# A change to a kernel

A Trainium2 kernel in raw Bass. Each change is traced through the code before it is run; then its result is given, and at the end why.

## The inputs

From the reference program:

~~~python
D_MODEL = 1024
BATCH = 1
SEQ = 256
DEPTH = 2
N_A_LAYERS = DEPTH // 2
N_B_LAYERS = DEPTH - N_A_LAYERS
EPS = 1e-6
D_FF = 2816
FFN_RES = 0.5
HGRN_HEADS = 8
HGRN_EXPAND = 128
HGRN_F_DIM = HGRN_HEADS * HGRN_EXPAND
HGRN_V_HEAD = D_MODEL // HGRN_HEADS
HGRN_CHUNK = 64
HGRN_IN_DIM = 2 * HGRN_F_DIM + 2 * D_MODEL
DIFF_HEADS = 8
DIFF_HEAD_DIM = D_MODEL // (2 * DIFF_HEADS)
DIFF_V_DIM = 2 * DIFF_HEAD_DIM
DIFF_Q_DIM = 2 * DIFF_HEADS * DIFF_HEAD_DIM
DIFF_KV_DIM = 2 * DIFF_HEADS * DIFF_HEAD_DIM + DIFF_HEADS * DIFF_V_DIM
Q_BLOCK = 128
N_BUCKETS = 32
MAX_DISTANCE = 128
kernel_name = "yoco_hgrn2_diffattn_macaron"
_drawn_inputs = setup_inputs
def setup_inputs(seed: int = 0) -> dict:
    key = jax.random.key(seed)
    ks = jax.random.split(key, 16)
    f32 = jnp.float32
    def nrm(k, shape, fan_in):
        return jax.random.normal(k, shape, f32) * fan_in ** -0.5
    def gain(k, shape):
        return 1.0 + 0.02 * jax.random.normal(k, shape, f32)
    return {
        "x": jax.random.normal(ks[0], (BATCH, SEQ, D_MODEL), f32),
        "norm_w": gain(ks[1], (DEPTH, 3, D_MODEL)),
        "ffn_w_in": nrm(ks[2], (DEPTH, 2, D_MODEL, 2 * D_FF), D_MODEL),
        "ffn_w_out": nrm(ks[3], (DEPTH, 2, D_FF, D_MODEL), D_FF),
        "hgrn_w_in": nrm(ks[4], (N_A_LAYERS, D_MODEL, HGRN_IN_DIM), D_MODEL),
        "hgrn_lower_bounds": 0.1 * jax.random.normal(ks[5], (DEPTH, HGRN_F_DIM), f32),
        "hgrn_gnorm_w": gain(ks[6], (N_A_LAYERS, HGRN_V_HEAD)),
        "hgrn_w_out": nrm(ks[7], (N_A_LAYERS, D_MODEL, D_MODEL), D_MODEL),
        "kv_norm_w": gain(ks[8], (D_MODEL,)),
        "w_kv": nrm(ks[9], (D_MODEL, DIFF_KV_DIM), D_MODEL),
        "rel_bias": 0.5 * jax.random.normal(ks[10], (N_BUCKETS, DIFF_HEADS), f32),
        "diff_w_q": nrm(ks[11], (N_B_LAYERS, D_MODEL, DIFF_Q_DIM), D_MODEL),
        "diff_lambda": 0.1 * jax.random.normal(ks[12], (N_B_LAYERS, 4, DIFF_HEAD_DIM), f32),
        "diff_subln_w": gain(ks[13], (N_B_LAYERS, DIFF_V_DIM)),
        "diff_w_out": nrm(ks[14], (N_B_LAYERS, D_MODEL, D_MODEL), D_MODEL),
        "final_norm_w": gain(ks[15], (D_MODEL,)),
    }
def setup_inputs(seed=0):
    import zlib
    import numpy as np
    out = dict(_drawn_inputs(seed))
    spreads = {}
    factors = {'hgrn_lower_bounds': 6.85,
     'hgrn_gnorm_w': 4.164,
     'kv_norm_w': 4.4,
     'diff_subln_w': 5.939,
     'final_norm_w': 2.862}
    for name, (base, spread) in spreads.items():
        noise = np.random.default_rng([zlib.crc32(name.encode()), seed]).standard_normal(out[name].shape)
        drawn = base * np.exp(spread * noise) if base else spread * noise
        out[name] = __import__('jax').numpy.asarray(drawn.astype(out[name].dtype))
    for name, factor in factors.items():
        out[name] = (out[name] * factor).astype(out[name].dtype)
    return out
~~~

## The kernel

This version passes the check below. Parts that the changes do not touch are left out, as marked.

~~~python
import math
import concourse.bass as bass
import numpy as np
from concourse import mybir
from concourse.alu_op_type import AluOpType as ALU
F32 = mybir.dt.float32
F32R = mybir.dt.float32r
U32 = mybir.dt.uint32
ACT = mybir.ActivationFunctionType
AX_X = mybir.AxisListType.X
ds = bass.ds
P = 128
EPS = 1e-6
MASKED = -3.0e38
CHUNK = 64
# ... lines 16 to 19 left out
def shape_constants(T):
    ident = np.eye(P, dtype=np.float32)
# ... lines 22 to 31 left out
    return {"c_ident": ident, "c_causal": causal, "c_resets": np.ascontiguousarray(resets),
            "c_onehot": onehot}
def trunk(nc, x, norm_w, ffn_w_in, ffn_w_out, hgrn_w_in, hgrn_lower_bounds, hgrn_gnorm_w,
          hgrn_w_out, kv_norm_w, w_kv, rel_bias, diff_w_q, diff_lambda, diff_subln_w,
          diff_w_out, final_norm_w, c_ident, c_causal, c_resets, c_onehot, out):
    _, T, D = x.shape
    F = ffn_w_out.shape[2]
    H = rel_bias.shape[1]
    KD, KF, TB = D // P, F // P, T // P
    NP_IN = F // 256
    NP_OUT = D // 256
    HP = H // 2
    DH = diff_lambda.shape[2]
    LAMBDA_INIT = 0.8 - 0.6 * math.exp(-0.3 * 1)
    assert T == 256 and D == 1024 and KF == 22 and H == 8 and DH == 64
# ... lines 47 to 61 left out
    W_NORM = {0: 0, 1: KD, 2: 2 * KD, 3: 3 * KD, 4: 4 * KD, 5: 5 * KD, 6: 7 * KD}
    W_KV = 6 * KD
# ... lines 64 to 88 left out
    v_all, _ = place("v_all", [P, TB, D], F32)
# ... lines 90 to 92 left out
    ident, _ = place("ident", [P, P], F32)
# ... lines 94 to 108 left out
    sub_w = small[:, 60:61]
# ... lines 110 to 116 left out
    AX_, AY_ = at_hhi + 4 * KD * T, at_hlo + 4 * KD * T
    B2 = 4 * 512
    def scratch(name, shape, offset):
        return place(name, shape, F32, offset)[0]
    x_rows = scratch("x_rows", [P, TB, D], at_z)
    vec_rows = scratch("vec_rows", [P, P], at_z + 8192)
    lam_rows = scratch("lam_rows", [P, 4, DH], at_z + 8704)
    onehot = scratch("onehot", [N_BUCKETS, T], at_z + 9728)
    table = scratch("table", [N_BUCKETS, H], at_z + 10752)
    bias_rows = scratch("bias_rows", [H, T + P], at_z + 10784)
    lb_tmp = scratch("lb_tmp", [P, 4, 8], at_z + 12384)
    causal = scratch("causal", [P, P], at_w)
    resets = scratch("resets", [P, 2 * T], at_w + 512)
    hv = scratch("hv", [P, TB, 256], at_w + 512 + B2)
    hgate = scratch("hgate", [P, TB, 256], at_w + 512 + 2 * B2)
    kd_rows = scratch("kd_rows", [P, TB, 2, P], at_w + 512 + 3 * B2)
    a_T = scratch("a_T", [P, 2, TB, P], at_w + 512 + 4 * B2)
    state = scratch("state", [P, 2, 3, P], at_w + 512 + 5 * B2)
    fr, fg, kk, lg, bc, dm, dl, e0 = (
        scratch(n, [P, 2, T], at_z + j * B2) for j, n in enumerate(("fr", "fg", "kk", "lg", "bc", "dm", "dl", "e0")))
    e1, e2, e3, qr, sg, qq = (
        scratch(n, [P, 2, T], AX_ + j * B2) for j, n in enumerate(("e1", "e2", "e3", "qr", "sg", "qq")))
    qi, ki, kd, qe = (scratch(n, [P, 2, T], AY_ + j * B2) for j, n in enumerate(("qi", "ki", "kd", "qe")))
    o_sb = scratch("o_sb", [P, TB, 2, P], AY_ + 4 * B2)
    o_sq = scratch("o_sq", [P, TB, 2, P], AY_ + 5 * B2)
    bias = scratch("bias", [P, H, T], at_z)
    q_T = scratch("q_T", [P, 2 * HP, T], at_z + 8192)
# ... lines 144 to 149 stand in the diff
    banks = [nc.alloc_psum_tensor(f"bank{b}", [P, 512], F32) for b in range(8)]
    bias_dram = nc.dram_tensor("bias_scratch", [H, T + P], F32, kind="Internal")
    bias_wide = nc.dram_tensor("bias_wide", [P, H * (T + P)], F32, kind="Internal")
    def sem(name):
        return nc.alloc_semaphore(name)
    lot_landed = [sem(f"lot_landed{j}") for j in range(LOTS)]
    hi_split, lo_split, slab_used = sem("hi_split"), sem("lo_split"), sem("slab_used")
    x_landed = [sem(f"x_landed{j}") for j in range(2)]
    vec_landed = [sem("vec_landed_sp"), sem("vec_landed_act")]
    ident_landed, hg_landed = sem("ident_landed"), sem("hg_landed")
    tab_landed, lam_landed = sem("tab_landed"), sem("lam_landed")
    ones_set, neg_set, aT_zeroed, brow_set = sem("ones_set"), sem("neg_set"), sem("aT_zeroed"), sem("brow_set")
    x_turned, vec_turned, cols_ready = sem("x_turned"), sem("vec_turned"), sem("cols_ready")
    brow_done, brow_ready, bias_stored, bias_widened, bias_landed = (
        sem("brow_done"), sem("brow_ready"), sem("bias_stored"), sem("bias_widened"), sem("bias_landed"))
    lb_step, lb_exp, lam_dot, lam_exp, lam_step = (
        sem("lb_step"), sem("lb_exp"), sem("lam_dot"), sem("lam_exp"), sem("lam_step"))
    resid_act = sem("resid_act")
    even_done, half_ready, resid_ready = sem("even_done"), sem("half_ready"), sem("resid_ready")
    xh_ready, xl_ready, kxh_ready, kxl_ready = (
        sem("xh_ready"), sem("xl_ready"), sem("kxh_ready"), sem("kxl_ready"))
    sumsq_step, stat_done, ms_ready, rstd_ready, diag_ready, rb_done, rb_ready = (
        sem("sumsq_step"), sem("stat_done"), sem("ms_ready"), sem("rstd_ready"), sem("diag_ready"),
# ... lines 173 to 176 left out
        sem("fr_ready"), sem("fsig_ready"), sem("f_ready"), sem("lg_ready"), sem("bc_ready"), sem("d_ready"), sem("k_ready"))
    qr_ready, qsig_ready, q_ready = sem("qr_ready"), sem("qsig_ready"), sem("q_ready")
    e_ready, ki_ready, kqi_ready, qe_ready = sem("e_ready"), sem("ki_ready"), sem("kqi_ready"), sem("qe_ready")
    coreA_done, kdr_ready, aT_ready, coreB_done, st_ready = (
        sem("coreA_done"), sem("kdr_ready"), sem("aT_ready"), sem("coreB_done"), sem("st_ready"))
    hv_ready, gsig_ready, hgate_ready = sem("hv_ready"), sem("gsig_ready"), sem("hgate_ready")
    o_done, o_ready, osq_ready, oss_ready, oms_ready, ors_ready, on_step = (
        sem("o_done"), sem("o_ready"), sem("osq_ready"), sem("oss_ready"), sem("oms_ready"), sem("ors_ready"), sem("on_step"))
    oT_done, oh_ready, ol_ready = sem("oT_done"), sem("oh_ready"), sem("ol_ready")
    kv_ready, qT_ready = sem("kv_ready"), sem("qT_ready")
    sc_done, sc_ready, nmx_ready, exp_ready, rcp_ready, rl_ready, pr_ready, pT_done, pT_ready = (
        sem("sc_done"), sem("sc_ready"), sem("nmx_ready"), sem("exp_ready"), sem("rcp_ready"), sem("rl_ready"),
        sem("pr_ready"), sem("pT_done"), sem("pT_ready"))
    yw_ready, y_turned, y_stored = sem("yw_ready"), sem("y_turned"), sem("y_stored")
    y_ready = [sem(f"y_ready{tb}") for tb in range(TB)]
    def fh(pair):
        return 2 * (pair % 2), 2 * (pair % 2) + 1
    def u_of(head, c):
        j = (c // 2) * 2 + head
        return banks[6 + c % 2][:, j * P:(j + 1) * P]
    def out_bank(m, c):
        return ((0, 1, 2, 3, 5, 6, 4, 7), (0, 1, 2, 3, 4, 6, 5, 7))[m][c]
    def q_bank(j):
# ... lines 200 to 205 stand in the diff
    block.__enter__()
    @block.sync
    def _(sp):
        def lot(s, i, b, src):
            m = 2 * s + b
            kc = src.shape[1]
            if m >= LOTS:
                sp.wait_ge(lo_split, m - LOTS + 1 + 8 * i)
            sp.dma_start(raw[:, m % LOTS, 0:kc, :], src).then_inc(lot_landed[m % LOTS], 16)
        def slab(s, i, w, k_first, lots, col):
            for b, (k0, kc) in enumerate(lots):
                lot(s, i, b, w[:, k_first + k0:k_first + k0 + kc, ds(col, 256)])
        def ffn(base, l, j):
            win = ffn_w_in[l, j].rearrange("(k p) n -> p k n", p=P)
            wout = ffn_w_out[l, j].rearrange("(k p) n -> p k n", p=P)
            def pair(s, i, col):
                slab(s, i, win, 0, WHOLE, col)
                slab(s + 1, i, win, 0, WHOLE, col + F)
            start = 0
            if base == 0:
                pair(0, 0, 0)
                slab(2, 0, win, 0, WHOLE, 256)
                sp.dma_start(table[:], rel_bias).then_inc(tab_landed, 16)
# ... lines 229 to 277 left out
    def _(pe):
# ... lines 279 to 324 left out
        def tokens(s, i, bank, ahi, alo):
            for tb in range(TB):
# ... lines 327 to 338 left out
        def stat(r):
            pe.wait_ge(sumsq_step, (2 * KD - 1) * r - (r == 6))
            for tb in range(TB):
# ... lines 342 to 348 left out
        def bias_row():
            pe.wait_ge(tab_landed, 32)
            mm(banks[3][0:H, 0:T], table[:], onehot[:], start=True, stop=True).then_inc(brow_done, 1)
# ... lines 352 to 381 left out
            out_pair(sb, 0, 0, False)
            out_pair(sb + 4, 0, 2, False)
            out_pair(sb + 8, 0, 4, True)
            out_pair(sb + 12, 0, 6, True)
        def out_part(base, m, dp, g, k0, k1):
            o = banks[out_bank(m, 2 * dp + g)][:, 0:T]
            for k in range(k0, k1):
                if g == 0 and k % 4 == 0:
                    split_wait(base + dp, 0, k // 4)
                if g == 0:
                    pe.wait_ge(ol_ready, HP * m + k // 2 + 1)
                wc = slice(g * P, (g + 1) * P)
                ring = (base + dp) % RING
                ins = three(o, w_hi[:, ring, k, wc], w_lo[:, ring, k, wc], h_hi[:, k, :], h_lo[:, k, :],
                            k == 0, k == KD - 1)
            if k1 == KD:
                ins.then_inc(slab_used if g else even_done, 1)
        def mixer_out(base, m):
            for dp in range(NP_OUT):
                for g in range(2):
                    out_part(base, m, dp, g, KD - 2 if 2 * dp + g < (7, 6)[m] else 0, KD)
        def turn_out(m, p):
            pe.wait_ge(on_step, (2 * (p + 1) if m == 0 else 2 * HP + p + 1))
# ... lines 405 to 411 stand in the diff
            if c == 2:
                for q in range(2):
                    pe.wait_ge(vec_landed[q], 16 * 3)
                nc.tensor.transpose(banks[0][:, 0:NCOL], vec_rows[0:NCOL, :], ident[0:NCOL, 0:NCOL]).then_inc(vec_turned, 1)
            if c % 4 == 0:
                pe.wait_ge(x_landed[c // 4], 16)
            for tb in range(TB):
                ins = nc.tensor.transpose(banks[4 + c // 2][:, (c % 2) * T + tb * P:(c % 2) * T + (tb + 1) * P],
                                          x_rows[:, tb, c * P:(c + 1) * P], ident[:])
            if c % 2:
                ins.then_inc(x_turned, 1)
        pe.wait_ge(ones_set, 1)
        pe.wait_ge(cols_ready, 1)
        ffn(S_FFN1, 0, 0, 1, True)
        def core_a(i, after=True):
            pe.wait_ge(kqi_ready, i + 1)
            pe.wait_ge(ki_ready, i + 1)
            if after:
                pe.wait_ge(o_ready, i)
            for tb in range(TB):
                for head in range(2):
                    nc.tensor.transpose(banks[4][:, (2 * tb + head) * P:(2 * tb + head + 1) * P],
                                        kd[:, head, tb * P:(tb + 1) * P], ident[:])
            for head in range(2):
                for tb in range(TB):
                    t = slice(tb * P, (tb + 1) * P)
                    ins = mm(banks[5][:, (2 * head + tb) * P:(2 * head + tb + 1) * P], ki[:, head, t],
                             qi[:, head, t], start=True, stop=True)
            ins.then_inc(coreA_done, 1)
        def core_b(i):
            pe.wait_ge(kdr_ready, i + 1)
            pe.wait_ge(hv_ready, i + 1)
            for head in range(2):
                for c in range(3):
                    tok = slice(CHUNK * (c % 2), CHUNK * (c % 2) + CHUNK)
                    ins = mm(u_of(head, c), kd_rows[tok, c // 2, head, :],
                             hv[tok, c // 2, head * P:(head + 1) * P], start=True, stop=True)
            ins.then_inc(coreB_done, 1)
        def core_c(i):
# ... lines 451 to 453 left out
            for tb in range(TB):
                for head in range(2):
                    lo = (2 * tb + head) * P
                    ins = mm(banks[4][:, lo:lo + P], a_T[:, head, tb, :], hv[:, tb, head * P:(head + 1) * P],
                             start=True, stop=tb == 0)
                    for c in (2 * tb, 2 * tb + 1):
                        if c:
                            rows = slice(CHUNK * (c % 2), CHUNK * (c % 2) + CHUNK)
                            ins = mm(banks[4][rows, lo:lo + P], qe[:, head, c * CHUNK:(c + 1) * CHUNK],
                                     state[:, head, c - 1, :], start=False, stop=True, skip_group_check=tb == 0)
# ... lines 464 to 469 left out
        core_a(0, after=False)
# ... lines 471 to 520 left out
        def scores(h):
# ... lines 522 to 524 left out
            rows = slice(DH * (h % 2), DH * (h % 2) + DH)
            for m in range(2):
                bank = banks[2 * (h % 2) + m]
                n = m * HP + h // 2
                mm(bank[:, 0:P], q_T[rows, n, 0:P], k_T[rows, n, 0:P], start=True, stop=True)
                ins = mm(bank[:, P:NS], q_T[rows, n, P:T], k_T[rows, n, 0:T], start=True, stop=True)
            ins.then_inc(sc_done, 1)
        def turn_probs(h):
# ... lines 533 to 535 left out
            for j in range(3):
                ins = nc.tensor.transpose(banks[4][:, j * P:(j + 1) * P], pr[:, h % 2, j * P:(j + 1) * P], ident[:])
            ins.then_inc(pT_done, 1)
        def values(h):
# ... lines 540 to 550 left out
            ins = mm(o1, p_T[:, h % 2, 2 * P:NS], v_all[:, 1, vc], start=False, stop=True)
# ... lines 552 to 560 left out
        for h in range(H):
            if h + 2 < H:
# ... lines 563 to 568 left out
        pe.wait_ge(sc_ready, 4 * H)
        parts = [(dp, g) for dp in range(NP_OUT - 1) for g in range(2)]
        for k in range(0, KD - 2, 2):
            for j, (dp, g) in enumerate(parts):
# ... lines 573 to 575 left out
                if k == 0 and j == 1:
                    values(H - 1)
# ... lines 578 to 583 left out
        for c in range(KD):
            pe.wait_ge(yw_ready, c + 1)
            for tb in range(TB):
                bank = banks[2 * tb + c // 4]
                ins = nc.tensor.transpose(bank[:, (c % 4) * P:(c % 4 + 1) * P], y_w[:, c, tb * P:(tb + 1) * P], ident[:])
# ... lines 589 to 591 left out
    def _(act):
        A = nc.scalar.activation
        def split(s, i, lots):
            for b, (k0, kc) in enumerate(lots):
                split_lot(2 * s + b, i, k0, kc)
        def split_lot(m, i, k0, kc):
            s = m // 2
            act.wait_ge(lot_landed[m % LOTS], 16 * (m // LOTS + 1) + 16 * i)
            if m % 2 == 0 and s >= RING:
                act.wait_ge(slab_used, s - RING + 1 + 4 * i)
            A(w_hi[:, s % RING, k0:k0 + kc, :], raw[:, m % LOTS, 0:kc, :], ACT.Copy).then_inc(hi_split, 1)
        def x_high(r, c, i=0, f=1):
            act.wait_ge(resid_ready, 8 * r + c + 1 + f * i)
            cc = c + f * i
            if r == 3:
                A(kx_hi[:, ds(cc, 1), :], resid[:, ds(cc, 1), :], ACT.Copy,
                  scale=cols[:, ds(cc + W_KV, 1)]).then_inc(kxh_ready, 1)
            A(x_hi[:, ds(cc, 1), :], resid[:, ds(cc, 1), :], ACT.Copy,
              scale=cols[:, ds(cc + W_NORM[r], 1)]).then_inc(xh_ready, 1)
        def ffn(base, f, r_out):
            def pair(s, i, p, lots_g=WHOLE, lots_u=WHOLE):
                split(s + 4, i, lots_g)
                act.wait_ge(gate_scaled, NP_IN * f + p + 1 + 2 * i)
                A(gate_s[:, p % 2, :], gate_s[:, p % 2, :], ACT.Silu).then_inc(silu_ready, 1)
                split(s + 5, i, lots_u)
                act.wait_ge(hid_ready, NP_IN * f + p + 1 + 2 * i)
                A(h_hi[:, ds(2 * p + 4 * i, 2), :], gate_s[:, p % 2, :].rearrange("p (c t) -> p c t", c=2),
                  ACT.Copy).then_inc(hidh_ready, 1)
            pair(base, 0, 0)
            with act.Fori(0, 4) as i:
                pair(base + 2, i, 1)
                pair(base + 4, i, 2)
            pair(base + 18, 0, 9, QUARTERS[0][1], QUARTERS[1][1])
            pair(base + 20, 0, 10, QUARTERS[2][1], QUARTERS[3][1])
            sb = base + 2 * NP_IN
            def out_pair(s, i, dp, lots4):
                for q in range(3):
                    if lots4[q]:
                        split(s + 4 + q, i, lots4[q])
                for g in range(2):
                    if r_out < 6:
                        x_high(r_out, 2 * dp + g, i, 2)
                if lots4[3]:
                    split(s + 7, i, lots4[3])
            with act.Fori(0, NP_OUT - 1) as i:
                out_pair(sb, i, 0, [q[1] for q in QUARTERS])
            nxt = sb + 4 * NP_OUT
            out_pair(nxt - 4, 0, NP_OUT - 1, [WHOLE if nxt + q < S_END else None for q in range(4)])
        def mixer_out(base, r_out):
            for c in range(KD):
                x_high(r_out, c)
                if c == KD - 3:
# ... lines 644 to 652 stand in the diff
              scale=w).then_inc(oh_ready, 1)
        def x_first(c):
            A(x_hi[:, c, :], resid[:, c, :], ACT.Copy,
              scale=cols[:, c + W_NORM[0]:c + W_NORM[0] + 1]).then_inc(xh_ready, 1)
        def resid_chunks(j):
            act.wait_ge(x_turned, j + 1)
            for c in (2 * j, 2 * j + 1):
                A(resid[:, c, :], banks[4 + j][:, (c % 2) * T:(c % 2 + 1) * T], ACT.Copy).then_inc(resid_act, 1)
            for c in (2 * j, 2 * j + 1):
                act.wait_ge(resid_act, c // 4 * 2 + c % 2 + 1)
                x_first(c)
        act.dma_start(ident[:], c_ident).then_inc(ident_landed, 16)
        for v, row in VECTORS[1::2]:
            act.dma_start(vec_rows[row:row + v.shape[0], :], v).then_inc(vec_landed[1], 16)
        act.wait_ge(ones_set, 1)
        A(small[:, 61:62], ones[:, 0:1], ACT.Copy)
        act.wait_ge(cols_ready, 1)
        act.wait_ge(resid_ready, 2)
        x_first(0)
        act.wait_ge(resid_ready, 4)
        x_first(1)
        resid_chunks(1)
        split_lot(0, 0, 0, 4)
        act.wait_ge(resid_ready, 8)
        x_first(4)
        x_first(5)
        split_lot(1, 0, 4, 4)
        resid_chunks(3)
        split(1, 0, WHOLE)
        for tb in range(TB):
            ins = A(x_rows[:, tb, :], x_rows[:, tb, :], ACT.Square, accum_out=m_sq[:, tb:tb + 1])
        ins.then_inc(stat_done, 1)
        for s in range(2, 4):
            split(s, 0, WHOLE)
        act.wait_ge(lb_step, 2)
        A(lb_tmp[:, 2:4, :], lb_tmp[:, 0:2, :], ACT.Exp).then_inc(lb_exp, 1)
        act.wait_ge(lam_dot, 1)
        A(lam4[:, 2:4], lam4[:, 0:2], ACT.Exp).then_inc(lam_exp, 1)
        act.wait_ge(brow_ready, 1)
        act.wait_ge(brow_set, 1)
        act.dma_start(bias_dram[:, :], bias_rows[:]).then_inc(bias_stored, 16)
        ffn(S_FFN1, 0, 1)
        act.wait_ge(bias_stored, 16)
        act.dma_start(bias_wide[:, :], bias_dram.ap().rearrange("h r -> (h r)").partition_broadcast(P)
                      ).then_inc(bias_widened, 16)
        def head_pair(s, i, prev, first):
            n = i + (0 if first else prev + 1)
            split(s + 4, i, WHOLE)
            act.wait_ge(fr_ready, n + 1)
            A(fg[:], fr[:], ACT.Sigmoid).then_inc(fsig_ready, 1)
            split(s + 5, i, WHOLE)
            act.wait_ge(qr_ready, n + 1)
            A(sg[:], qr[:], ACT.Sigmoid).then_inc(qsig_ready, 1)
            act.wait_ge(f_ready, n + 1)
            A(lg[:], fg[:], ACT.Ln).then_inc(lg_ready, 1)
            act.wait_ge(d_ready, n + 1)
            A(e2[:], dm[:], ACT.Exp, scale=-1.0).then_inc(e_ready, 1)
            A(e3[:], dl[:], ACT.Exp).then_inc(e_ready, 1)
            A(e1[:], dm[:], ACT.Exp).then_inc(e_ready, 1)
            if not first:
# ... lines 713 to 719 stand in the diff
            if not first:
                act.wait_ge(on_step, 2 * (i + prev + 1))
            for tb in range(TB):
                ins = A(hgate[:, tb, :], banks[3][:, tb * 256:(tb + 1) * 256], ACT.Sigmoid, scale=r_col[:, tb:tb + 1])
            ins.then_inc(gsig_ready, 1)
            if not first:
                o_high(0, i + prev + 1, i + prev, cols[:, W_GN:W_GN + 1])
# ... lines 727 to 733 stand in the diff
        for j in range(8):
            split(S_KV + j + 4, 0, WHOLE)
        ffn(S_FFN3, 2, 4)
        act.wait_ge(bias_widened, 16)
        act.dma_start(bias[:], bass.AP(bias_wide, P - 1, [[H * (T + P) - 1, P], [T + P, H], [1, T]])
                      ).then_inc(bias_landed, 16)
        def exps(h):
            act.wait_ge(nmx_ready, h + 1)
            if h >= 2:
                act.wait_ge(rl_ready, h - 1)
            for m in range(2):
                for blk, (a, b) in enumerate(((0, P), (P, NS))):
                    j = 2 * m + blk
                    ins = A(sc[:, h % 2, m, a:b], sc[:, h % 2, m, a:b], ACT.Exp, bias=neg_mx(h)[:, j:j + 1],
                            accum_out=p_sum(h)[:, j:j + 1])
# ... lines 749 to 763 stand in the diff
        split(S_DIFF + 6, 0, WHOLE)
        exps(1)
        for h in range(H):
            act.wait_ge(pT_done, h + 1)
            A(p_T[:, h % 2, :], banks[4][:, 0:NS], ACT.Copy).then_inc(pT_ready, 1)
            if h + 2 < H:
# ... lines 770 to 778 stand in the diff
        act.wait_ge(rstd_ready, 7)
        for half in range(2):
            A(y_rows[:, 0, half * 512:(half + 1) * 512], banks[half][:], ACT.Copy, scale=r_col[:, 0:1]).then_inc(y_ready[0], 1)
    @block.vector
    def _(dve):
        V = nc.vector
        def split(s, i, lots):
            for b, (k0, kc) in enumerate(lots):
                split_lot(2 * s + b, i, k0, kc)
        def split_lot(m, i, k0, kc):
            s = m // 2
            dve.wait_ge(hi_split, m + 1 + 8 * i)
            V.tensor_tensor(w_lo[:, s % RING, k0:k0 + kc, :], raw[:, m % LOTS, 0:kc, :],
                            w_hi[:, s % RING, k0:k0 + kc, :].bitcast(F32), ALU.subtract).then_inc(lo_split, 1)
        def x_low(r, c, i=0, f=1):
            cc = c + f * i
            if r == 3:
                dve.wait_ge(kxh_ready, c + 1 + f * i)
                V.scalar_tensor_tensor(kx_lo[:, ds(cc, 1), :], resid[:, ds(cc, 1), :], cols[:, ds(cc + W_KV, 1)],
                                       kx_hi[:, ds(cc, 1), :].bitcast(F32), ALU.mult, ALU.subtract).then_inc(kxl_ready, 1)
            dve.wait_ge(xh_ready, 8 * r + c + 1 + f * i)
            V.scalar_tensor_tensor(x_lo[:, ds(cc, 1), :], resid[:, ds(cc, 1), :], cols[:, ds(cc + W_NORM[r], 1)],
                                   x_hi[:, ds(cc, 1), :].bitcast(F32), ALU.mult, ALU.subtract).then_inc(xl_ready, 1)
# ... lines 802 to 808 left out
        def diagonal(r):
            dve.wait_ge(rstd_ready, r + 1)
            for tb in range(TB):
                ins = V.tensor_scalar(diag[:, tb * P:(tb + 1) * P], ident[:], r_col[:, tb:tb + 1], None, ALU.mult)
# ... lines 813 to 861 left out
                    if ns < S_END:
                        split(ns, 0, lots)
                chunk(s, 2 * dp, 0, lambda: dve.wait_ge(even_done, NP_OUT * (r_out - 1) + dp + 1))
                chunk(s, 2 * dp + 1, 1, lambda: dve.wait_ge(slab_used, s + 4))
                if nxt[3][1] < S_END:
                    split(nxt[3][1], 0, nxt[3][2])
        def mixer_out(base, m, r_out):
            for c in range(KD):
                if c % 2 == 0:
                    dve.wait_ge(even_done, NP_OUT * (r_out - 1) + c // 2 + 1)
                else:
                    dve.wait_ge(slab_used, base + c // 2 + 1)
                V.tensor_tensor(resid[:, c, :], resid[:, c, :], banks[out_bank(m, c)][:, 0:T], ALU.add).then_inc(resid_ready, 1)
                if c not in (0, KD - 2):
                    x_low(r_out, c - 1)
                if c == KD - 3:
                    x_low(r_out, c)
                    split(base + RING, 0, WHOLE)
            x_low(r_out, KD - 1)
            for q in range(1, RING):
                split(base + RING + q, 0, WHOLE)
        def o_norm(n, gated):
            dve.wait_ge(osq_ready, n)
# ... lines 885 to 894 stand in the diff
                V.tensor_tensor(o_sb[:].rearrange("p b h e -> p b (h e)"), o_sb[:].rearrange("p b h e -> p b (h e)"),
                                hgate[:], ALU.mult).then_inc(on_step, 1)
        def o_low(m, n, p, w):
            dve.wait_ge(oh_ready, n)
            V.scalar_tensor_tensor(h_lo[:, ds(2 * p, 2), :], pair_ap(turn_bank(m)[:]), w,
                                   h_hi[:, ds(2 * p, 2), :].bitcast(F32), ALU.mult, ALU.subtract).then_inc(ol_ready, 1)
        def resid_chunks(j):
            dve.wait_ge(x_turned, j + 1)
            for c in (2 * j, 2 * j + 1):
                V.tensor_copy(resid[:, c, :], banks[4 + j][:, (c % 2) * T:(c % 2 + 1) * T]).then_inc(resid_ready, 2)
        resid_chunks(0)
        dve.wait_ge(vec_turned, 1)
        V.tensor_copy(cols[:], banks[0][:, 0:NCOL]).then_inc(cols_ready, 1)
        dve.wait_ge(cols_ready, 1)
        x_low(0, 0)
        x_low(0, 1)
        resid_chunks(2)
        x_low(0, 2)
        x_low(0, 3)
        split_lot(0, 0, 0, 4)
        x_low(0, 4)
        x_low(0, 5)
        split_lot(1, 0, 4, 4)
        x_low(0, 6)
        x_low(0, 7)
        ms(0)
        for s in range(1, 4):
            split(s, 0, WHOLE)
            if s == 1:
                diagonal(0)
                dve.wait_ge(brow_done, 1)
                V.tensor_copy(bias_rows[:, 0:T], banks[3][0:H, 0:T]).then_inc(brow_ready, 1)
        lbr = cols[:, W_LB:W_LB + 2 * KD].rearrange("p (l c) -> p l c", l=2)
        V.tensor_tensor(lb, lbr[:, 0, :], lbr[:, 1, :], ALU.max).then_inc(lb_step, 1)
        dve.wait_ge(lb_step, 1)
        V.tensor_tensor(lb_tmp[:, 0:2, :], lbr, lb.unsqueeze(1).to_broadcast([P, 2, KD]), ALU.subtract).then_inc(lb_step, 1)
        dve.wait_ge(lam_landed, 16)
        for j in range(2):
            ins = V.tensor_tensor_reduce(out=lam_rows[:, 2 * j, :], in0=lam_rows[:, 2 * j, :], in1=lam_rows[:, 2 * j + 1, :],
                                         scale=1.0, scalar=0.0, op0=ALU.mult, op1=ALU.add, accum_out=lam4[:, j:j + 1])
        ins.then_inc(lam_dot, 1)
        dve.wait_ge(lb_exp, 1)
        V.tensor_tensor(om_lb, lb_tmp[:, 2, :], lb_tmp[:, 3, :], ALU.add).then_inc(lb_step, 1)
        dve.wait_ge(lb_step, 3)
        V.reciprocal(lb, om_lb).then_inc(lb_step, 1)
        dve.wait_ge(lb_step, 4)
# ... lines 941 to 947 left out
        V.tensor_scalar(sub_w, cols[:, W_SUB:W_SUB + 1], 1.0 - LAMBDA_INIT, None, ALU.mult).then_inc(lam_step, 1)
# ... lines 949 to 961 left out
        def b_evac(n):
            dve.wait_ge(coreB_done, n + 1)
            for head in range(2):
                V.tensor_copy(state[:, head, 0, :], u_of(head, 0)).then_inc(st_ready, 1)
            for c in (1, 2):
                for head in range(2):
                    dve.wait_ge(st_ready, 6 * n + 2 * c + head - 1)
                    V.scalar_tensor_tensor(state[:, head, c, :], state[:, head, c - 1, :],
                                           e0[:, head, c * CHUNK + CHUNK - 1:c * CHUNK + CHUNK],
                                           u_of(head, c), ALU.mult, ALU.add).then_inc(st_ready, 1)
        def c_evac(n):
            dve.wait_ge(o_done, n + 1)
            V.tensor_copy(o_sb[:].rearrange("p b h e -> p (b h e)"), banks[4][:]).then_inc(o_ready, 1)
        def head_pair(s, i, prev, first):
            n = i + (0 if first else prev + 1)
            pv = None if first else i + prev
# ... lines 978 to 993 left out
            for head in range(2):
                hc = 2 * n + head
                ins = V.tensor_scalar(fg[:, head, :], fg[:, head, :], small[:, ds(hc + 16, 1)], small[:, ds(hc + 8, 1)],
# ... lines 997 to 1010 left out
            for tb in range(TB):
                ins = V.tensor_scalar(hv[:, tb, :], banks[2][:, tb * 256:(tb + 1) * 256], r_col[:, tb:tb + 1], None, ALU.mult)
            ins.then_inc(hv_ready, 1)
            if not first:
                o_norm(pv + 1, True)
# ... lines 1016 to 1018 left out
            if not first:
                o_scale(pv + 1, True, 2 * (pv + 1))
# ... lines 1021 to 1023 left out
            for tb in range(TB):
# ... lines 1025 to 1027 left out
            if not first:
                o_low(0, pv + 1, pv, cols[:, W_GN:W_GN + 1])
# ... lines 1030 to 1036 left out
        o_norm(HP, True)
        dve.wait_ge(hgate_ready, HP)
        o_scale(HP, True, 2 * HP)
        o_low(0, HP, last, cols[:, W_GN:W_GN + 1])
# ... lines 1041 to 1046 left out
        for j in range(8):
            dve.wait_ge(slab_used, S_KV + j + 1)
            if j < 4:
                V.tensor_tensor(k_T[:, 2 * j:2 * j + 2, :], pair_ap(banks[kv_bank(j)][:]), bcast(rstd_b), ALU.mult).then_inc(kv_ready, 1)
            else:
                for tb in range(TB):
                    ins = V.tensor_scalar(v_all[:, tb, (j - 4) * 256:(j - 3) * 256], banks[kv_bank(j)][:, tb * 256:(tb + 1) * 256],
                                          r_col[:, tb:tb + 1], None, ALU.mult)
                ins.then_inc(kv_ready, 1)
            split(S_KV + j + 4, 0, WHOLE)
        ffn(S_FFN3, 2, 3, 4, False, 4)
        def add_bias(h):
            dve.wait_ge(sc_done, h + 1)
            if h >= 2:
                dve.wait_ge(pr_ready, 2 * (h - 1))
            for m in range(2):
                for blk, (a, b) in enumerate(((0, P), (P, NS))):
                    j = 2 * m + blk
                    V.tensor_tensor_reduce(out=sc[:, h % 2, m, a:b], in0=banks[2 * (h % 2) + m][:, a:b],
                                           in1=bias[:, h, P - a:T], scale=1.0, scalar=MASKED, op0=ALU.add, op1=ALU.max,
                                           accum_out=neg_mx(h)[:, j:j + 1]).then_inc(sc_ready, 1)
            dve.wait_ge(sc_ready, 4 * (h + 1))
            V.tensor_scalar(neg_mx(h), neg_mx(h), -1.0, None, ALU.mult).then_inc(nmx_ready, 1)
        def q_evac(j):
            n = (0, HP, 2, HP + 2)[j]
# ... lines 1072 to 1077 stand in the diff
        dve.wait_ge(rb_ready, 5)
        q_evac(0)
        split(S_DIFF + 4, 0, WHOLE)
        q_evac(1)
        split(S_DIFF + 5, 0, WHOLE)
        dve.wait_ge(bias_landed, 16)
        add_bias(0)
        add_bias(1)
        dve.wait_ge(lam_step, 3)
        for h in range(H):
            dve.wait_ge(exp_ready, h + 1)
            V.reciprocal(p_r1(h), p_sum(h)[:, 0:2])
            V.reciprocal(p_r2, p_sum(h)[:, 2:4]).then_inc(rcp_ready, 1)
            dve.wait_ge(rcp_ready, h + 1)
            V.scalar_tensor_tensor(p_rl, p_sum(h)[:, 0:2], neg_lam, p_r2, ALU.mult, ALU.mult).then_inc(rl_ready, 1)
            dve.wait_ge(rl_ready, h + 1)
            for blk, (a, b) in enumerate(((0, P), (P, NS))):
# ... lines 1095 to 1101 stand in the diff
                split(S_DIFF + 6, 0, WHOLE)
            for later in ((), (2, 3))[h] if h < 2 else (h + 2,):
# ... lines 1104 to 1119 stand in the diff
        ms(6)
        dve.wait_ge(y_turned, 1)
        dve.wait_ge(rstd_ready, 7)
        for half in range(2):
            V.tensor_scalar(y_rows[:, 1, half * 512:(half + 1) * 512], banks[2 + half][:], r_col[:, 1:2], None,
                            ALU.mult).then_inc(y_ready[1], 1)
    @block.gpsimd
    def _(pool):
        G = nc.gpsimd
        G.memset(ones[:], 1.0).then_inc(ones_set, 1)
        G.memset(neg_half, -0.5).then_inc(neg_set, 1)
        G.memset(bias_rows[:, T:T + P], MASKED).then_inc(brow_set, 1)
        G.memset(a_T[:], 0.0).then_inc(aT_zeroed, 1)
        pool.wait_ge(neg_set, 1)
        def stats(r):
            before = (2 * KD - 1) * (r - 1)
            def squares(dst, c, chunk):
                pool.wait_ge(resid_ready, chunk + 8 * r + 1)
                G.tensor_tensor(dst[:], resid[:, c, :], resid[:, c, :], ALU.mult).then_inc(sumsq_step, 1)
            def add(wait):
                pool.wait_ge(sumsq_step, wait)
                G.tensor_tensor(sumsq[:], sumsq[:], square[:], ALU.add).then_inc(sumsq_step, 1)
            pool.wait_ge(stat_done, r)
# ... lines 1143 to 1155 left out
        def head_pair(n, prev):
            pool.wait_ge(qsig_ready, n + 1)
            if prev is not None:
                pool.wait_ge(qe_ready, prev + 1)
# ... lines 1160 to 1162 left out
            if prev is not None:
                pool.wait_ge(coreA_done, prev + 1)
# ... lines 1165 to 1169 left out
            if prev is not None:
                o_rstd(prev + 1)
# ... lines 1172 to 1203 left out
~~~

## The check

Each version is built for the chip and then run in the instruction-level simulator with its race detector on. The run must end, and the outputs must be finite and agree with the reference within bounds. A version can fail by a data race, a semaphore race, a deadlock, NaN or inf, wrong values, a read of memory that it has not written, or a refusal by the build. The simulator fills memory that was never written with NaN and refuses most reads of bytes that still belong to an earlier tile.

## Change 1, to the kernel above

~~~diff
--- before.py
+++ after.py
@@ -144,6 +144,7 @@
     NS = P + T
     sc = scratch("sc", [P, 2, 2, NS], AX_)
     pr = scratch("pr", [P, 2, NS], AX_ + 4 * 4 * NS)
+    o_pairs = scratch("o_pairs", [P, 2, TB, 2, P], AX_ + 6 * 4 * NS)
     p_T = scratch("p_T", [P, 2, NS], AY_)
     y_rows = scratch("y_rows", [P, TB, D], at_z)
     y_w = scratch("y_w", [P, KD, T], at_w)
@@ -200,6 +201,8 @@
         return (0, 1, 6, 7)[j]
     def kv_bank(j):
         return (0, 1, 6, 7, 2, 3, 6, 7)[j]
+    def out_rows(m, p):
+        return o_sb[:] if m == 0 else o_pairs[:, p % 2]
     def turn_bank(m):
         return banks[(7, 5)[m]]
     block = nc.Block()
@@ -405,7 +408,7 @@
             for head in range(2):
                 for tb in range(TB):
                     ins = nc.tensor.transpose(turn_bank(m)[:, head * T + tb * P:head * T + (tb + 1) * P],
-                                              o_sb[:, tb, head, :], ident[:])
+                                              out_rows(m, p)[:, tb, head, :], ident[:])
             ins.then_inc(oT_done, 1)
         pe.wait_ge(ident_landed, 16)
         for c in range(KD):
@@ -644,9 +647,9 @@
                     split(base + RING, 0, WHOLE)
             for q in range(1, RING):
                 split(base + RING + q, 0, WHOLE)
-        def o_square(n):
+        def o_square(n, rows):
             act.wait_ge(o_ready, n)
-            A(o_sq[:], o_sb[:], ACT.Square).then_inc(osq_ready, 1)
+            A(o_sq[:], rows, ACT.Square).then_inc(osq_ready, 1)
         def o_high(m, n, p, w):
             act.wait_ge(oT_done, n)
             A(h_hi[:, ds(2 * p, 2), :], turn_bank(m)[:].rearrange("p (c t) -> p c t", c=2), ACT.Copy,
@@ -713,7 +716,7 @@
                 act.wait_ge(qe_ready, i + prev + 1)
             A(e0[:], bc[:], ACT.Exp).then_inc(e_ready, 1)
             if not first:
-                o_square(i + prev + 1)
+                o_square(i + prev + 1, o_sb[:])
             split(s + 6, i, WHOLE)
             split(s + 7, i, WHOLE)
             act.wait_ge(slab_used, s + 4 + 4 * i)
@@ -727,7 +730,7 @@
         head_pair(S_HGRN, 0, -1, True)
         with act.Fori(0, HP - 1) as i:
             head_pair(S_HGRN + 4, i, 0, False)
-        o_square(HP)
+        o_square(HP, o_sb[:])
         o_high(0, HP, HP - 1, cols[:, W_GN:W_GN + 1])
         mixer_out(S_HOUT, 2)
         ffn(S_FFN2, 1, 3)
@@ -749,15 +752,12 @@
             ins.then_inc(exp_ready, 1)
         def o_rows(p):
             act.wait_ge(o_done, HP + p + 1)
-            if p:
-                act.wait_ge(oT_done, HP + p)
-                o_high(1, HP + p, p - 1, sub_w)
             for tb in range(TB):
                 for head in range(2):
-                    ins = A(o_sb[:, tb, head, :], banks[6 + p % 2][:, (2 * tb + head) * P:(2 * tb + head + 1) * P],
+                    ins = A(out_rows(1, p)[:, tb, head, :], banks[6 + p % 2][:, (2 * tb + head) * P:(2 * tb + head + 1) * P],
                             ACT.Copy, scale=p_r1(2 * p + head)[:, tb:tb + 1])
             ins.then_inc(o_ready, 1)
-            o_square(HP + p + 1)
+            o_square(HP + p + 1, out_rows(1, p))
         split(S_DIFF + 4, 0, WHOLE)
         split(S_DIFF + 5, 0, WHOLE)
         exps(0)
@@ -770,9 +770,13 @@
                 exps(h + 2)
             if h % 2 and h >= 3:
                 o_rows(h // 2 - 1)
+            if h % 2 == 0 and h >= 6:
+                o_high(1, HP + h // 2 - 2, h // 2 - 3, sub_w)
+        o_high(1, 2 * HP - 2, HP - 3, sub_w)
         split(S_DIFF + 7, 0, WHOLE)
         o_rows(HP - 1)
-        o_high(1, 2 * HP, HP - 1, sub_w)
+        for p in (HP - 2, HP - 1):
+            o_high(1, HP + p + 1, p, sub_w)
         mixer_out(S_DOUT, 5)
         ffn(S_FFN4, 3, 6)
         act.wait_ge(y_turned, 1)
@@ -885,10 +889,10 @@
             V.tensor_reduce(o_ss.rearrange("p (b h) -> p b h", b=TB), o_sq[:], AX_X, ALU.add).then_inc(oss_ready, 1)
             dve.wait_ge(oss_ready, n)
             V.tensor_scalar(o_ms, o_ss, 1.0 / P, EPS, ALU.mult, ALU.add).then_inc(oms_ready, 1)
-        def o_scale(n, gated, n_step):
+        def o_scale(n, gated, n_step, rows=o_sb[:]):
             dve.wait_ge(ors_ready, n)
             rs = o_rs.unsqueeze(2).to_broadcast([P, 4, P])
-            flat = o_sb[:].rearrange("p b h e -> p (b h) e")
+            flat = rows.rearrange("p b h e -> p (b h) e")
             V.tensor_tensor(flat, flat, rs, ALU.mult).then_inc(on_step, 1)
             if gated:
                 dve.wait_ge(on_step, n_step - 1)
@@ -1072,6 +1076,8 @@
             dve.wait_ge(slab_used, S_DIFF + j + 1)
             V.scalar_tensor_tensor(q_T[:, n:n + 2, :], pair_ap(banks[q_bank(j)][:]), DH ** -0.5, bcast(rstd_b),
                                    ALU.mult, ALU.mult).then_inc(qT_ready, 1)
+        def scale(p):
+            o_scale(HP + p + 1, False, 0, out_rows(1, p))
         ms(4)
         diagonal(4)
         rb_copy(4)
@@ -1095,7 +1101,7 @@
                 V.scalar_tensor_tensor(pr[:, h % 2, a:b], sc[:, h % 2, 1, a:b], p_rl[:, blk:blk + 1],
                                        sc[:, h % 2, 0, a:b], ALU.mult, ALU.add).then_inc(pr_ready, 1)
             if h % 2 and h >= 5:
-                o_scale(HP + h // 2 - 1, False, 0)
+                scale(h // 2 - 2)
             if h < 2:
                 q_evac(2 + h)
             if h == 0:
@@ -1104,16 +1110,16 @@
                 if later < H:
                     add_bias(later)
             if h % 2 == 0 and h >= 4:
-                if h >= 6:
-                    o_low(1, HP + h // 2 - 2, h // 2 - 3, sub_w)
                 o_norm(HP + h // 2 - 1, False)
+            if h % 2 and h >= 7:
+                o_low(1, HP + h // 2 - 2, h // 2 - 3, sub_w)
+        o_norm(2 * HP - 1, False)
         o_low(1, 2 * HP - 2, HP - 3, sub_w)
-        o_norm(2 * HP - 1, False)
+        scale(HP - 2)
         split(S_DIFF + 7, 0, WHOLE)
-        o_scale(2 * HP - 1, False, 0)
+        o_norm(2 * HP, False)
         o_low(1, 2 * HP - 1, HP - 2, sub_w)
-        o_norm(2 * HP, False)
-        o_scale(2 * HP, False, 0)
+        scale(HP - 1)
         o_low(1, 2 * HP, HP - 1, sub_w)
         mixer_out(S_DOUT, 1, 5)
         ffn(S_FFN4, 3, 5, 6, True, 6)
~~~

### Trace

1. Hunks in order.
- `o_pairs` [P,2,TB,2,P] is placed at AX_ + 6*4*NS.
- `out_rows(m, p)` returns `o_sb` for m=0 and slot p%2 of `o_pairs` for m=1.
- `turn_out` transposes from `out_rows`.
- `o_square` takes its rows; three callers pass `o_sb[:]`.
- `o_rows` loses `wait_ge(oT_done, HP + p)` and the `o_high` for p-1, and writes and squares `out_rows(1, p)`.
- ACT: `o_high` p=0 moves to h=6, p=1 to after the loop, p=2 to after `o_rows(3)`, ahead of p=3.
- `o_scale` takes rows; `scale(p)` wraps it.
- DVE: `o_low` p=0 moves from h=6 to the end of h=7; the tail is reordered.

2. Space, with NS = 384. `sc` takes 2*2*384*4 = 6144 bytes, `pr` takes 3072, and `pr` ends at AX_+9216 = AX_+6*4*NS. `o_pairs` takes 4096 and ends at AX_+13312. AX_ is at_hhi + 8192, so the end is at_hhi + 21504. `h_hi` is indexed to chunk 21 by FFN pair 10, hence 22*1024 = 22528 bytes. The new tile meets neither `pr` nor chunks 0..7 used by the mixer. Closed by the arithmetic.

3. Operands. `o_pairs[:, p % 2]` is [P,TB,2,P], the same shape as `o_sb[:]`, in SBUF and F32. ACT, DVE and PE may read it, and ACT and DVE may write it. First write: `o_rows(p)`. Readers: the square behind `o_ready`, the scale behind `osq_ready` through the norm chain, and the transpose behind `on_step` 2*HP+p+1. No reader precedes the writer.

4. Slot reuse in `o_pairs`. Does `o_rows(2)` overwrite slot 0 before `turn_out(1, 0)` has read it? ACT at h=6 runs `o_high(1, 5, 0, sub_w)`, which waits `oT_done` 5, and `o_rows(2)` runs at h=7. Does `o_rows(3)` overwrite slot 1 too soon? `o_high(1, 6, 1, sub_w)` stands before it and waits `oT_done` 6. The DVE scale of each slot precedes its transpose through `on_step`. Both reuses close.

5. The removed wait also covered `o_sq`, which remains a single buffer. Writer: `A(o_sq[:], rows, ACT.Square)`, which now waits only `o_ready` n, a count raised by ACT's own copies. Reader: `V.tensor_reduce(..., o_sq[:], ...)` in `o_norm(n)`. The overwrite must follow the previous reduce, so each trip needs testing.

6. First trip: square n=5 is issued by ACT at h=3, and `o_norm(5)` by DVE at the end of h=4. Square n=6 is at ACT h=5, after `wait_ge(pT_done, 6)`. That comes from `turn_probs(5)`, which consumes `pr` for h=5, written by DVE after `o_norm(5)`. The wait in `turn_probs` is left out, but the data needs `pr_ready` for h=5. With it, this overwrite is ordered.

7. Middle trip: reduce n=6 is at DVE h=6. Square n=7 is at ACT h=7 behind `pT_done` 8, hence behind `pr` for h=7, issued after that reduce. The same chain holds.

8. Last trip: reduce n=7 is `o_norm(2 * HP - 1, False)`, now after the DVE loop. Square n=8 is in `o_rows(HP - 1)`, after the ACT loop. ACT's waits from square 7 to square 8 are:
- `oT_done` 6, in `o_high` for p=1;
- the waits of `split(S_DIFF + 7)`;
- `o_done` 8 in `o_rows(3)`;
- `o_ready` 8, ACT's own.

9. Does `oT_done` 6 imply reduce 7? It follows `turn_out(1, 1)`, which waits `on_step` 10, raised by `scale(1)` in DVE h=7. Reduce 7 comes later on DVE: `scale(1)`, `o_low` p=0, then `o_norm(7)`. It does not.

10. Do the split waits imply it? Lots of S_DIFF+7 need `lo_split` counts only of earlier lots. DVE's last split before the tail is `split(S_DIFF + 6, 0, WHOLE)` at h=0. DVE's split of S_DIFF+7 comes after `scale(HP - 2)` and itself waits `hi_split` of ACT's split of S_DIFF+7, so ACT cannot be waiting for it. `slab_used` here concerns a slab RING earlier, a projection slab that is already used. It does not.

11. Does `o_done` 8 imply it? It comes from `values(H - 1)`, issued in the k=0, j=1 part. Its inputs are `p_T` for h=7 and `v_all`. Out parts at k=0 wait `ol_ready` HP+1 = 5, which is `o_low` p=0, still ahead of reduce 7 on DVE. Some waits in `values` are left out, but its printed inputs and bank 7 (pair 1, read by `o_rows(1)`) need nothing that DVE signals after reduce 7. No printed edge leads from reduce 7 to square 8.

12. In the old code `o_rows(3)` began with `wait_ge(oT_done, HP + 3)`. That is `turn_out(1, 2)`, behind `on_step` 11 from the p=2 scale, which waits `ors_ready` 7 and so follows reduce 7. This edge is gone. Square 8 (ACT writes 2048 bytes per partition of `o_sq`) and reduce 7 (DVE reads them) are unordered.

13. Bank 5. `turn_out(1, 1)` writes it after `on_step` 10. `o_low` p=0 reads bank 5 and now follows `scale(1)` on DVE, where formerly it preceded it. The PE position of `turn_out(1, 1)` is left out; it is safe only if an `ol_ready` 5 wait stands before it. For p=2 and p=3, `o_low` p-1 precedes `scale(p)`, so those close.

14. Progress. ACT h=6 needs `turn_out(1, 0)`, whose `on_step` 9 comes from DVE h=5. DVE h=7 `o_low` p=0 needs that `o_high`. The tail norm 7 needs square 7 at ACT h=7, whose `o_done` 7 is from pair 2. No cycle shows in the printed lines.

15. `o_ss`, `o_ms`, `o_rs`: `o_norm(7)` follows `scale(1)` and `o_norm(8)` follows `scale(2)`, each of which waited `ors_ready` for its predecessor. Those single buffers stay ordered.

16. Weighing: the firm fault is the `o_sq` overwrite, ACT against DVE. It is unordered whatever the timing, and a race detector should report it. The bank 5 hazard is possible and of the same kind. Space, operands and progress hold, so the expected first failure is a data race.

Verdict before the run: it fails with a data race (chance of passing: 10 in 100).

### Result

The version failed with a data race.

~~~text
PsumBankConflict: PSUM bank conflict (core 0): PE WRITE(bank5) and the earlier Activation READ(bank5) both use PSUM bank 5, partitions 0-31, and nothing orders them: the earlier instruction is Activation instruction #522 and engine PE is only synchronized with Activation instructions through #521.
Prior Instruction I-8529 : ACT Activation wait:S[oT_done]>=5 out=[dt.float32r@h_hi_54_set:[[5632, 128], [1, 512]]] in=[dt.float32@bank5_set:[[512, 128], [1, 512]], 0, dt.float32@small_70_set+60:[[84, 128], [1, 1]], 0] func=ActivationFunctionType.Copy  update:S[oh_ready]++1
Current Instruction I-6106 :  PE Matmult wait:S[on_step]>=10 out=[dt.float32@bank5_set:[[512, 128], [1, 128]]] in=[dt.float32@ident_62_set:[[128, 128], [1, 128]], dt.float32@o_pairs_109_set+512:[[1024, 128], [1, 128]]] start_tensor_calc=True stop_tensor_calc=True is_transpose=True tile_size=(128, 128) tile_position=(0, 0) 
~~~

## Trying a fix

The PE write is `turn_out(1, 1)` (`on_step` 10, slot 1 of `o_pairs`); the earlier ACT read is `o_high(1, 5, 0, sub_w)` (`oT_done` 5). Step 13 doubted this write, but named only `o_low` as reader. Formerly `o_rows(1)` ran `o_high` p=0 before its copies, so `o_ready` 6 and then `on_step` 10 followed the read. Now it runs at ACT h=6, after those copies, and `o_low` p=0 follows `scale(1)`. The transpose must follow both readers: `ol_ready` HP + p does that, because `o_low` waits for `oh_ready`; returning the calls would undo the change. Steps 8 to 12 show the same slip on `o_sq`: square 8 needs reduce 7, which `oss_ready` HP + p supplies.

~~~diff
--- before.py
+++ after.py
@@ -406,4 +406,6 @@
         def turn_out(m, p):
             pe.wait_ge(on_step, (2 * (p + 1) if m == 0 else 2 * HP + p + 1))
+            if m and p:
+                pe.wait_ge(ol_ready, HP + p)
             for head in range(2):
                 for tb in range(TB):
@@ -758,4 +760,5 @@
                             ACT.Copy, scale=p_r1(2 * p + head)[:, tb:tb + 1])
             ins.then_inc(o_ready, 1)
+            act.wait_ge(oss_ready, HP + p)
             o_square(HP + p + 1, out_rows(1, p))
         split(S_DIFF + 4, 0, WHOLE)
~~~

Bank 5 is rewritten only after both readers of the previous pair, and `o_sq` only after its last reduce. The new waits could deadlock, but `o_low` p=0 needs only `oh_ready` 5 from ACT h=6, and reduce 7 needs only square 7, already issued. The place of `turn_out(1, 1)` is left out; it likely follows `values(6)`, which keeps the wait satisfiable. A hidden ordering in left-out lines is the remaining risk, so a pass is likely. Chance of passing: 87 in 100.

The patched version passed the check.

The pass bears out the bank 5 cause; the patched version was not run on a chip. The patch cures the fault and keeps `o_pairs` and the moved calls. For pair 1 it adds only the order that the single bank needs, as the transpose may not run beside the reads of pair 0; for pairs 2 and 3 the new wait repeats order that DVE already gave. The `oss_ready` wait was not tested alone. The forecast guessed where `turn_out(1, 1)` stands.

## Why change 1 failed

The deciding rule comes from the check's message and the Trainium skill's PSUM page: two engines on one bank and quadrant must be ordered, whichever SBUF slot the data comes from. Before the change, ACT's program order and DVE's `o_low` at h = 6 gave that order.

That page says overlap raises `PSUM_COLLISION` and gives mostly wrong reads; a late read would take pair 1's transpose for pair 0. The values on a chip can thus be wrong; whether the accesses overlap there was not tried.

The trace in hindsight. The ranked cause was another pair: steps 12 and 16 put the `o_sq` overwrite first, while the message reports bank 5. Step 13 reached part of the real cause: it had the bank and the write, but not ACT's moved read. Step 4 had placed that `o_high` at h = 6 without testing its bank. Step 1 miscounts: two callers of `o_square` pass `o_sb[:]`, not three, and `o_rows` passes `out_rows(1, p)`; nothing later rests on it.

Steps 6, 10, 11 and 13 rested partly on left-out lines. The first run settles step 13's doubt: no wait protected the ACT read. No run reported the `o_sq` race, as the first stopped earlier and the patched version already held the `oss_ready` wait. On the printed lines steps 8 to 12 hold, so that wait has a reason, though no run shows it was needed.

To carry over. When a change removes a wait or moves a consumer later, as doubling a buffer did here, check every single resource that shared its ordering, here the one PSUM transpose bank and the single `o_sq`. For each engine reading such a resource, look for a chain from its read to the next write.
